# A change to a kernel

A Trainium2 kernel in raw Bass. Each change is traced through the code before it is run; then its result is given, and at the end why.

## The inputs

From the reference program:

~~~python
D_MODEL = 1024
BATCH = 1
SEQ = 256
DEPTH = 2
HEAD_DIM = 64
MIX_WIDTH = D_MODEL
GROUP_WIDTH = MIX_WIDTH // 2
N_HEADS = GROUP_WIDTH // HEAD_DIM
CONV_WIDTH = 31
MOBA_BLOCK = 256
MOBA_TOPK = 3
MOBA_Q_CHUNK = 32
NSA_KV_HEADS = 2
NSA_KV_WIDTH = NSA_KV_HEADS * HEAD_DIM
NSA_CMP_LEN = 32
NSA_CMP_STRIDE = 16
NSA_CMP_HIDDEN = 256
NSA_SEL_BLOCK = 64
NSA_TOPN = 16
NSA_WINDOW = 512
NSA_Q_CHUNK = 64
NSA_FORCE = 1e4
SWA_KV_HEADS = 2
SWA_KV_WIDTH = SWA_KV_HEADS * HEAD_DIM
SWA_WINDOW = 128
BAND_Q_BLOCK = 128
EPS = 1e-6
NEG = -1e30
TINY = 1e-30
EVEN_SIZES = (GROUP_WIDTH, GROUP_WIDTH, GROUP_WIDTH, GROUP_WIDTH, GROUP_WIDTH, GROUP_WIDTH, GROUP_WIDTH)
ODD_SIZES = (GROUP_WIDTH, NSA_KV_WIDTH, NSA_KV_WIDTH, NSA_KV_WIDTH, NSA_KV_WIDTH, NSA_KV_WIDTH,
             NSA_KV_WIDTH, 3 * N_HEADS, GROUP_WIDTH, GROUP_WIDTH, SWA_KV_WIDTH, SWA_KV_WIDTH, GROUP_WIDTH)
EVEN_IN = sum(EVEN_SIZES)
ODD_IN = sum(ODD_SIZES)
DEPTH_2 = 1
RET_HEADS = 4
RET_DK = 256
def setup_inputs(seed=0):
    out = dict(first_inputs(seed))
    for name, value in second_inputs(seed + 1).items():
        if name != "x":
            out[name + "_2"] = value
    return out
def setup_inputs(seed=0):
    import zlib
    import numpy as np
    out = dict(_drawn_inputs(seed))
    spreads = {}
    factors = {'norm_g': 4.363,
     'a_conv_b': 3.586,
     'a_ln_g': 8.0,
     'a_ln_b': 8.0,
     'b_qnorm_g': 8.0,
     'b_knorm_g': 8.0,
     'c_qnorm_g': 8.0,
     'c_knorm_cmp_g': 8.0,
     'c_knorm_slc_g': 8.0,
     'c_knorm_win_g': 8.0,
     'c_pos_k': 8.0,
     'c_pos_v': 35.793,
     'c_k_b1': 8.0,
     'c_k_b2': 37.169,
     'c_v_b1': 35.309,
     'c_v_b2': 22.521,
     'd_qnorm_g': 8.0,
     'd_knorm_g': 8.0,
     'd_sinks': 41.216,
     'norm1_g_2': 5.464,
     'ret_gn_g_2': 37.312,
     'ret_gn_b_2': 36.731,
     'norm2_g_2': 17.156,
     'norm_f_g_2': 24.008,
     'rel_bias_2': 27.355}
    for name, (base, spread) in spreads.items():
        noise = np.random.default_rng([zlib.crc32(name.encode()), seed]).standard_normal(out[name].shape)
        drawn = base * np.exp(spread * noise) if base else spread * noise
        out[name] = jnp.asarray(drawn.astype(out[name].dtype))
    for name, factor in factors.items():
        out[name] = (out[name] * factor).astype(out[name].dtype)
    return out
~~~

## The kernel

This version passes the check below. Parts that the changes do not touch are left out, as marked.

~~~python
import numpy as np
import concourse.bass as bass
from concourse import mybir
from contextlib import ExitStack
F32 = mybir.dt.float32
F32R = mybir.dt.float32r
ALU = mybir.AluOpType
ACT = mybir.ActivationFunctionType
AX = mybir.AxisListType
P = 128
S = 256
TT = S // P
D = 1024
KD = D // P
GW = 512
HD = 64
# ... lines 17 to 25 left out
NRAW = 4
NHI = 3
# ... lines 28 to 38 left out
OD_ONE = dict(kcvc=((512, 256),), kskw=((768, P), (1024, P)), vsvw=((896, P), (1152, P)), vdgt=((2456, P), (1280, 24)),
              kd=((2328, P),))
IN2 = dict(rq=0, rk=1024, rv=2048, rg=4096, ga=10752, gb=11776)
IN2_ATT = 6144
PAIRED = ("qc0", "qc1", "qd0", "qd1", "zc0", "zc1", "zd0", "zd1")
RET_FILL = [x.split() for x in ("aq0_0 aq0_1", "ak0_0 ak0_1", "aq1_0 aq1_1", "ak1_0", "ak1_1", "aq2_0 aq2_1", "av0", "av1", "av2")]
BEFORE_NORM = dict(x1=("kcvc", "kskw"), x2=("ak2_0", "ak2_1"), x3=("f1_0", "f1_1"))
# ... lines 46 to 53 stand in the diff
ADA_FIRST = ("ad2a", "ad2b", "ad3a", "ad3b")
ADA_VECTOR = ("ad4a", "ad5a", "ad4b", "ad5b", "ad6a", "ad7a", "ad6b", "ad7b")
ADA_LATE = tuple(f"ad{g}{x}" for g in range(8, 12) for x in "ab")
BRANCHES = ["wr0"] + [f"wa{i}" for i in range(4)] + [f"wr{i}" for i in range(1, 4)]
def fills_of(fill):
    return list(dict.fromkeys(x.split(".")[0] for items in fill for x in items if x != "/" and x[1] != ":"))
def late(items):
    return [x for x in items if x[:2] == "L:"]
def prompt(items):
    return [x[2:] for x in items if x[:2] == "E:"]
# ... lines 64 to 66 left out
def group_plan():
    own = lambda names: [(n, [n]) for n in names]
    parts_of = lambda n: [f"{n}a", f"{n}b"] if n[:2] == "ad" else list(ADA_FIRST) if n == "modA" else [n]
# ... lines 70 to 92 left out
PLAN = group_plan()
GROUPS = [g for g, _ in PLAN]
GROUP_AT = {n: i for i, n in enumerate(GROUPS)}
UNITS_OF = dict(PLAN)
WEIGHTS = list(dict.fromkeys(u for _, us in PLAN for u in us))
WEIGHT_AT = {n: i for i, n in enumerate(WEIGHTS)}
LAST_READ = {u: max(i for i, (_, us) in enumerate(PLAN) if u in us) for u in WEIGHTS}
BANKED = [g for g in GROUPS if f"{g}:1" not in GROUP_AT and g not in BEFORE_NORM["x2"] + BEFORE_NORM["x3"]]
FILL_AT = {n: i for i, n in enumerate(BANKED)}
TWO = {"zb0", "zc0", "sp_kd", "wo1_0", "wo1_1", *fills_of(FILL_B), *fills_of(FILL_CD)}
def take_banks():
    bank, uses, last, count = {}, {}, {}, {}
    for n, g in enumerate(BANKED):
        b = min(range(2 if g in TWO else NPP), key=lambda x: last.get(x, -1))
        bank[g], uses[g] = b, count.get(b, 0)
        last[b], count[b] = n, uses[g] + 1
    return bank, uses
# ... lines 110 to 116 stand in the diff
    if u in OD_ONE:
        return 8, sum(n for _, n in OD_ONE[u])
    if u[:2] in ("wr", "f2"):
        return 16, 128
    return (4, 512) if u[:2] in ("wa", "ad", "rv", "av") else (8, 256)
def take_slots(units, slots_of):
    at, before, last = [], [], {}
    for n, u in enumerate(units):
        at.append(min(slots_of(n, u), key=lambda x: last.get(x, -1)))
        before.append(last.get(at[-1]))
        last[at[-1]] = n
    return at, before
RAW_MORE, HI_MORE = ("wr1a", "f1_0"), ("wa1", "wr1a")
EARLY = [NRAW + 2 + i for i in range(3)]
ALONE = {u: NRAW + 5 + i % 5 for i, u in enumerate(ADA_VECTOR)}
ALONE.update((u, NRAW + 9) for u in ADA_LATE)
ALONE.update((u, NRAW + 10 + i % 2) for i, u in enumerate(ADA_FIRST))
def raw_slots_of(n, u):
    if u in ALONE:
# ... lines 136 to 150 stand in the diff
            LOADS.remove(_u)
        LOADS.insert(LOADS.index(_before), _u)
def loads_after():
    out, most = {}, -1
    for u in LOADS:
        before = RAW_BEFORE[WEIGHT_AT[u]]
        if u in ADA_FIRST:
            most = max(most, GROUP_AT[FIRST_AFTER[ADA_FIRST.index(u)]])
        elif u in ADA_LATE:
            most = max(most, GROUP_AT[LATE_AFTER[ADA_LATE.index(u)]])
        elif u in ADA_VECTOR:
            at = ADA_VECTOR.index(u)
            most = max(most, GROUP_AT["wo1_3" if at < 4 else "rq0" if at == 4 else "rk3"])
        elif before is not None:
            most = max(most, LAST_READ[WEIGHTS[before]])
        elif u in RAW_MORE:
            most = max(most, GROUP_AT["wr0"] - 1 if u == RAW_MORE[0] else GROUP_AT["wr3"])
# ... lines 168 to 207 left out
UNITS = attention_units()
# ... lines 209 to 211 left out
    return sum(key_tiles(i) for i in range(u))
PART = {p: [u for u in range(len(UNITS)) if UNITS[u][0] == p] for p in "bcda"}
STEPS_TO = {p: UNITS[PART[p][-1]][1] + 1 for p in "bcda"}
# ... lines 215 to 222 left out
def mixer_kernel(nc, a, out):
    ctx = ExitStack()
    with ctx:
        sems = {}
        def sem(name):
            if name not in sems:
                sems[name] = ctx.enter_context(nc.semaphore(name))
            return sems[name]
# ... lines 231 to 287 left out
        L = 12288
# ... lines 289 to 301 left out
        yT1 = place(L + 4232, KD, S)
# ... lines 303 to 357 left out
        raw_in = [sem(f"raw_in{i}") for i in range(NRAW + 12)]
        hi_ready, lo_ready = sem("hi_ready"), sem("lo_ready")
        bank_free = [sem(f"bank_free{i}") for i in range(NPP)]
        proj_ready = sem("proj_ready")
# ... lines 362 to 371 left out
        pv_ready, po_free = sem("pv_ready"), sem("po_free")
        y_hi, y_ready = sem("y_hi"), sem("y_ready")
# ... lines 374 to 416 left out
        def _(sp):
# ... lines 418 to 421 left out
            for u in LOADS[1:]:
                n = WEIGHT_AT[u]
                before = RAW_BEFORE[n]
                if u in ADA_FIRST:
                    at = ADA_FIRST.index(u)
                    if at == 0:
                        sp.wait_ge(y_ready, 4)
                    elif at == 1:
                        sp.wait_ge(proj_ready, GROUP_AT["kskw"] + 1)
                    else:
                        sp.wait_ge(sem("first_used"), 2 * at - 2)
                elif u in ADA_LATE:
                    if u == ADA_LATE[0]:
                        sp.wait_ge(sem("ada_used"), 5)
                    else:
                        sp.wait_ge(sem("late_used"), 2 * ADA_LATE.index(u))
                elif u in ADA_VECTOR:
                    at = ADA_VECTOR.index(u)
                    if at < 4:
                        sp.wait_ge(po_free, STEPS_TO["d"])
                    elif at == 4:
                        sp.wait_ge(h_ready, KD * (STREAM["x2"] + 1))
                    else:
                        sp.wait_ge(sem("ada_used"), at - 4)
                elif before is not None:
                    sp.wait_ge(proj_ready, LAST_READ[WEIGHTS[before]] + 1)
                elif u == RAW_MORE[0]:
                    sp.wait_ge(po_free, STEPS_TO["a"])
                elif u == RAW_MORE[1]:
                    sp.wait_ge(proj_ready, GROUP_AT["wr3"] + 1)
# ... lines 452 to 466 left out
                if u == "rq3":
                    sp.wait_ge(proj_ready, GROUP_AT[BEFORE_NORM["x2"][1]] + 1)
# ... lines 469 to 483 left out
        def _(pool):
            def low(u):
                n, m = WEIGHT_AT[u], SPLIT_AT[u]
                kt, w = unit_shape(u)
                pool.wait_ge(hi_ready, m + 1)
                for i in range(4):
                    at = slice(kt * w // 4 * i, kt * w // 4 * (i + 1))
                    nc.gpsimd.tensor_tensor(lo_slots[RAW_AT[n]][:, at], raw_slots[RAW_AT[n]][:, at],
                                            hi_slots[HI_AT[m]][:, at].bitcast(F32), ALU.subtract).then_inc(lo_ready, 1)
            for u in SPLIT:
                if u == "bk1":
                    for k in range(KD):
# ... lines 496 to 502 stand in the diff
        @block.tensor
        def _(pe):
            state = dict(filled=0, norm=0, head=0, stream=0, lo=-1)
            def begin(name):
                assert state["filled"] <= FILL_AT[name] < state["filled"] + NPP, name
# ... lines 508 to 510 left out
            def end(last):
                last.then_inc(proj_ready, 1)
                state["filled"] += 1
            def weight(u):
                n, m = WEIGHT_AT[u], SPLIT_AT[u]
                kt, w = unit_shape(u)
                pe.wait_ge(lo_ready, 4 * m + 2)
                return cut(hi_slots[HI_AT[m]][:, 0:kt * w], w), cut(lo_slots[RAW_AT[n]][:, 0:kt * w], w)
            def second_half(u, k):
                if k == unit_shape(u)[0] // 2 and state["lo"] < SPLIT_AT[u]:
                    pe.wait_ge(lo_ready, 4 * SPLIT_AT[u] + 4)
# ... lines 522 to 527 left out
            def plain(name, src, wait=None, ks=range(KD), fresh=True, done=True):
                b = begin(name) if fresh else bank(name)
                u = UNITS_OF[name][0]
                w = whole(u)
                n = unit_shape(u)[1] // P
                todo = [(k, j) for k in ks for j in range(n)] if wait else [(k, j) for j in range(n) for k in ks]
                for i, (k, j) in enumerate(todo):
                    if wait and j == 0:
                        wait(k)
                    first = fresh and (k == ks[0] if not wait else i == 0)
                    last = nc.tensor.matmul(b[:, S * j:S * j + S], w[:, k, P * j:P * j + P], src[:, k, :], start=first,
                                            stop=done and (k == ks[-1] if not wait else i == len(todo) - 1))
                if done:
                    end(last)
            def features(name, hi, lo, chunks, wait=None):
# ... lines 543 to 548 left out
                by_k = wait is not None and name[:2] not in ("wr", "f2")
                if by_k:
                    todo.sort(key=lambda x: x[1])
                for i, (j, k, whi, wlo, u, in_unit) in enumerate(todo):
                    first = i == 0 or not by_k and todo[i - 1][0] != j
                    stop = i == len(todo) - 1 or not by_k and todo[i + 1][0] != j
                    if wait is not None and (todo[i - 1][1] != k if by_k and i else j == 0):
                        wait(k)
# ... lines 557 to 564 left out
            def project(name, fresh=None):
                wait = None if fresh is None else lambda k: pe.wait_ge(h_ready, KD * fresh + k + 1)
                u = UNITS_OF[name][0]
                if u not in SPLIT_AT:
                    return plain(name, h_zero, wait)
                features(name, *h_parts, [[(u, P * j, 0)] for j in range(unit_shape(u)[1] // P)], wait)
            def two_units(names, stretches, pair=None, done=True):
                pair = pair or dict(banks=[None, None])
                for stretch in stretches:
                    ks, products, wait = stretch
                    final = done and stretch is stretches[-1]
                    for i, name in enumerate(names):
                        u = UNITS_OF[name][0]
                        fresh = pair["banks"][i] is None
                        if fresh:
                            pair["banks"][i] = begin(name)
                        w = weight(u)
                        for k in ks:
                            if i == 0:
                                wait(k)
                            for j in range(2):
                                for low, part in products:
                                    if low:
                                        second_half(u, k)
                                    last = nc.tensor.matmul(pair["banks"][i][:, S * j:S * j + S], w[low][:, k, P * j:P * j + P],
                                                            parts[:, part, k, :], start=fresh,
                                                            stop=final and (k, j, (low, part)) == (ks[-1], 1, products[-1]))
                                    fresh = False
                        if final:
                            end(last)
                return pair
            every = ((0, 0), (1, 0), (0, 1))
            def convolved(lo, hi):
                return [((2 * c, 2 * c + 1), every, lambda k, n=n: pe.wait_ge(y_ready, n + 1)) for n, c in enumerate(Y_ORDER) if lo <= n < hi]
            def split_tokens(name, n, fresh=None):
                b = begin(name)
                whi, wlo = weight(name)
                for t in range(TT):
                    for k in range(KD):
                        if t == 0 and fresh is not None:
                            pe.wait_ge(h_ready, KD * fresh + k + 1)
# ... lines 606 to 611 left out
            def token_rows(name, middle=None):
                banks = [None] * TT
                for half in "ab":
# ... lines 615 to 627 left out
                    if half == "a":
                        last.then_inc(proj_ready, 1)
# ... lines 630 to 686 left out
            def scores(u):
# ... lines 688 to 693 left out
                    for group in key_groups("kd" if part == "d" else "kskw"):
# ... lines 695 to 702 left out
                else:
                    q = dict(b=bqT, c=qcT, d=qdT)[part]
                    for bi in range(2):
                        for f in range(2):
                            lo, b = HD * f, 2 * at + bi
# ... lines 708 to 716 left out
            def transposes(u, r):
# ... lines 718 to 720 left out
                before = rounds_before(u) + r - (part != "a")
                if before > 0:
                    pe.wait_ge(pt_ready, before)
# ... lines 724 to 728 left out
            def mix(u):
                part, step, br, last_br, at, qt, n = UNITS[u]
                if step == STEPS_TO["b"]:
                    pe.wait_ge(sem("first_flipped"), len(ADA_FIRST) // 2)
                pe.wait_ge(pt_ready, rounds_before(u + 1))
                if step:
                    pe.wait_ge(po_free, step)
# ... lines 736 to 757 left out
            def token_sums(chunks, done):
                for c in range(4):
                    last = nc.tensor.matmul(st[:, 0:S], ones[:], chunks[:, c, :], start=c == 0, stop=c == 3)
                last.then_inc(sem(done), 1)
            def between(name):
                if name == "N:kd":
                    spread("sp_kd", 0, 1, "kd")
                elif name[:2] == "ad":
                    ada(name)
                elif name == "modA":
                    pe.wait_ge(sem("ada_cols"), ADA_ONE // 4)
                    mod_columns(name, fold, ada_cols, 0, ADA_ONE)
                elif name == "B:wo0":
# ... lines 771 to 777 stand in the diff
                elif name == "L:sq":
                    pe.wait_ge(sem("ln_sq"), 1)
                    token_sums(cut(wide[:, 1024:2048], S), "ln_sum")
                elif "." in name:
# ... lines 782 to 789 stand in the diff
                dst = b[:, 2 * c:2 * c + S]
                src = h_one if src is None and name not in SPLIT_AT else src
                if src is not None:
                    w = whole(name)
# ... lines 794 to 804 left out
            def attention(units, fill, begun=0):
                for u in units[begun:2]:
                    scores(u)
                for i, u in enumerate(units):
                    if i + 2 < len(units):
                        scores(units[i + 2])
                    before, after = around(fill[i])
# ... lines 812 to 821 left out
            def narrow_attention(units, fill):
                for i, u in enumerate(units):
                    if i and i + 2 < len(units):
                        scores(units[i + 2])
                    for r in range(key_tiles(u)):
                        transposes(u, r)
                    if not i:
                        scores(units[2])
                    if i and UNITS[u - 1][3]:
                        mix(u - 1)
                    for name in fill[i]:
                        between(name)
                mix(units[-1])
# ... lines 835 to 891 left out
            pe.wait_ge(*evacuated("bv1"))
            pe.wait_ge(*evacuated(last_in(2, "zb0")))
            narrow_attention(PART["b"], FILL_B)
            def gained_products(name, i, ks):
# ... lines 896 to 900 left out
                for k in ks:
                    if i == 0:
                        pe.wait_ge(sem("gain_parts"), gain_parts_of(name, k))
                    for j in range(2):
# ... lines 905 to 907 left out
                        hi, lo = parts_at[:, 0, k, 0:n], parts_at[:, 1, k, 0:n]
# ... lines 909 to 912 left out
                if ks[-1] == KD - 1:
                    if name == "x1":
                        end(last)
                    else:
                        last.then_inc(proj_ready, 1)
            def around_norm(name, part=None):
                n = NORM_AT[name]
                assert n == state["norm"]
                if part is not None:
                    pe.wait_ge(sc_free, PART[part][-1] + 1)
                    pe.wait_ge(pt_ready, rounds_before(PART[part][-1] + 1))
                    pe.wait_ge(po_free, STEPS_TO[part])
                gained_products(name, 0, range(6))
                pe.wait_ge(norm_done, n)
                pe.wait_ge(sem("sq_total"), pairs_before(name) + 1)
                column_sums(0, True, True).then_inc(norm_sum, 1)
                state["norm"] += 1
# ... lines 930 to 936 stand in the diff
                elif i > 1:
                    project(f"wo0_{i}")
            for i in range(4):
                convolved_product(i)
            around_norm("x1")
            split_tokens("vsvw", 2 * P, 1)
            head_sums("kskw")
            project("qc0")
            spread("sp_ks", 0, 1, "kskw")
            spread("sp_kw", 1, 1, "kskw")
            project("qc1")
            head_sums("qc0")
            split_tokens("vdgt", P + 24)
            head_sums("qc1")
# ... lines 951 to 984 left out
            project("kd")
            head_sums("qd1")
# ... lines 987 to 993 left out
            scores(PART["c"][0])
            chunk("zc0", "0")
            head_sums("kd")
            scores(PART["c"][1])
            chunk("zc0", "1")
            pe.wait_ge(*evacuated("vsvw"))
            pe.wait_ge(*evacuated("vdgt"))
            pe.wait_ge(*evacuated("vc2"))
# ... lines 1002 to 1011 stand in the diff
            for name in [f"rq{i}" for i in range(4)] + [f"rk{i}" for i in range(4)]:
                project(name, 2 if name == "rq0" else None)
            for i in range(RH):
                token_rows(f"rv{i}")
            def dilated_fill(names):
                for name in names:
                    if name[1] == "v":
                        token_rows(name)
                    else:
                        project(name)
            for h in range(RH):
# ... lines 1023 to 1049 left out
                if h == RH - 1:
                    pe.wait_ge(sem("late_fold_in"), 16)
                    pe.wait_ge(sem("late_table"), len(ADA_VECTOR) + len(ADA_LATE) >> 1)
                    mod_columns("modD", late_fold, late_table, 0, ADA - ADA_ONE)
                pe.wait_ge(sem("ret_normed"), 2 * h + 2)
                for half in range(2):
                    b = begin(f"rt{h}_{half}")
                    for j in range(2):
                        for t in range(TT):
                            c = P * (2 * half + j)
# ... lines 1060 to 1064 left out
            scores(PART["a"][0])
            token_rows("av2", lambda: scores(PART["a"][1]))
            for t in range(TT):
                pe.wait_ge(*evacuated(f"av2:{t}"))
            attention(PART["a"], FILL_A, 2)
# ... lines 1070 to 1083 stand in the diff
            for i in range(4):
                merged_product(i)
            around_norm("x3", "a")
            for i in range(2, 16):
                project(f"f1_{i}", 3 if i == 2 else None)
            for i in range(8):
                wait = (lambda k: pe.wait_ge(sem("hid_ready"), k // 2 + 1)) if i == 0 else None
                features(f"f2_{i}", hid_hi, hid_lo, [[(f"f2_{i}a", 0, 0), (f"f2_{i}b", 0, 16)]], wait)
                if i and i % 2 == 0:
                    stream_sums("xf", i // 2 - 1)
            stream_sums("xf", 3)
            stream_spread("xf")
            assert state["filled"] == len(BANKED) and state["norm"] == len(NORMS)
# ... lines 1097 to 1120 stand in the diff
                act.wait_ge(proj_ready, GROUP_AT[name] + 1)
                return bank(name)
            def copy_out(name, dst, fn=ACT.Copy, scale=1.0):
                b = ready(name)
                nc.scalar.activation(dst, b[:], fn, scale=scale).then_inc(free_of(name), 1)
            def copy_tokens(name, dst, n=256, fn=ACT.Copy):
                b = ready(name)
                nc.scalar.activation(dst, cut(b[:], S)[:, :, 0:n], fn).then_inc(free_of(name), 1)
            def head_squares(name, dst):
                w = NORM_W.get(name, 512)
                b = ready(name)
                act.wait_ge(norm_sum, NORM_AT[name])
                nc.scalar.activation(sq[:, 0:w], b[:, 0:w], ACT.Square).then_inc(norm_sq, 1)
                if name in Q_NORMS:
                    nc.scalar.activation(dst, b[:], ACT.Copy, scale=col(Q_GAIN[name[1] if name[0] == "q" else "b"])) \
# ... lines 1136 to 1138 left out
            def root(name):
# ... lines 1140 to 1143 left out
                if name in STREAM:
                    act.wait_ge(norm_sum, NORM_AT[name] + 1)
                    act.wait_ge(norm_done, NORM_AT[name])
                    nc.scalar.activation(stream_rstd, st[:, 0:4], ACT.Sqrt, bias=eps, scale=1.0 / D).then_inc(norm_sqrt, 1)
# ... lines 1148 to 1151 left out
            def table(fn):
                nc.scalar.activation(stat[:, 2, 19:20], ones[:, 0:1], fn).then_inc(sem("table"), 1)
                state["table"] = state.get("table", 0) + 1
                act.wait_ge(sem("table"), state["table"])
            def stream_squares(lo, hi, after):
                act.wait_ge(*(evacuated(after) if isinstance(after, str) else after))
                nc.scalar.activation(wide[:, S * lo:S * hi], fl(xT[:, lo:hi]), ACT.Square).then_inc(stream_sq, 1)
# ... lines 1159 to 1181 left out
            def transposed_out(u, rounds):
                part, step, br, last_br, at, qt, n = UNITS[u]
                m = 3 if part == "a" else 4
                for r in rounds:
                    act.wait_ge(tr_ready, rounds_before(u) + r + 1)
                    old = step if part == "c" or "c" in (UNITS[max(u - 1, 0)][0], UNITS[max(u - 2, 0)][0]) else step - 1
                    if old > 0:
                        act.wait_ge(pv_ready, old)
# ... lines 1190 to 1192 left out
                    nc.scalar.activation(pT(u, br, r)[0:w, 0:m, :], cut(transposed(u, r)[0:w, 0:P * m], P), ACT.Copy).then_inc(pt_ready, 1)
            two = lambda t, i: fl(t[:, 2 * i:2 * i + 2])
            hi_of = lambda i: fl(parts[:, 0, 2 * i:2 * i + 2])
            def between(name):
                if name[0] == "z":
# ... lines 1198 to 1204 stand in the diff
                elif name == "L:var":
                    act.wait_ge(sem("ln_var"), 1)
                    nc.scalar.activation(rstd[:, 0:S], rstd[:, 0:S], ACT.Sqrt).then_inc(sem("ln_sqrt"), 1)
                elif name == "L:scale":
                    convolved_high(Y_ORDER[0])
                    copy_out("za1", tmp[:, 1], fn=ACT.Silu)
                    act.wait_ge(sem("ln_scaled"), 1)
                    for c in range(4):
                        if c == 3:
                            convolved_high(Y_ORDER[1])
                        nc.scalar.activation(wide[:, 1024 + S * c:1024 + S * c + S], yT0[:, c, :], ACT.Silu, bias=col("a_ln_b", c),
                                             scale=col("a_ln_g", c)).then_inc(sem("ln_silu"), 1)
                elif name[:2] == "rg":
                    i = int(name[2])
                    if i >= 2:
                        act.wait_ge(sem("rg_done"), i - 1)
                    copy_out(name, tmp[:, i % 2], fn=ACT.Silu)
# ... lines 1222 to 1227 stand in the diff
            def attention(units, fill, begun=0):
                for u in units[begun:1]:
                    exps(u)
                for i, u in enumerate(units):
                    before, after = around(fill[i])
                    for name in before + after:
                        if name[1] != ":":
                            passing(name.split(".")[0])
                    if i + 1 < len(units):
                        exps(units[i + 1])
                    for name in before:
# ... lines 1239 to 1243 left out
                    if UNITS[u][0] == "a":
                        operand_high([(yret_piece(j), yretT[:, 2 * j:2 * j + 2], [(sem("rg_done"), j + 1), (sc_ready, PART["a"][2 * (j // AG) + 1] + 1)])
                                      for j in YRET_AFTER.get(i, ())])
            def narrow_attention(units, fill):
                exps(units[0])
                for i, u in enumerate(units):
                    for name in prompt(fill[i]):
                        between(name)
                    if i + 1 < len(units):
                        exps(units[i + 1])
                    transposed_out(u, range(key_tiles(u)))
                    for name in late(fill[i]):
                        between(name)
                    for name in fill[i]:
                        if name[1] != ":":
                            passing(name.split(".")[0])
            def operand_high(pieces):
                for i, (dst, src, wait) in enumerate(pieces):
                    for w in wait:
                        act.wait_ge(*w)
                    nc.scalar.activation(dst, src, ACT.Copy).then_inc(y_hi, 1)
# ... lines 1265 to 1297 left out
            def output_parts(layer, stream, gain, shift):
                hi, before = x_gain[stream][:, 0], 4 * layer
                if layer:
                    act.wait_ge(sem("gain_ready"), layer)
                if layer < 2:
                    act.wait_ge(pv_ready, STEPS_TO["d" if layer else "b"])
                else:
                    act.wait_ge(proj_ready, GROUP_AT["wr3"] + 1)
# ... lines 1306 to 1308 left out
                for i in range(4):
                    name = f"wo{layer}_{i}"
                    passing(name)
                    act.wait_ge(sem("x_in_bank"), before + i + 1)
# ... lines 1313 to 1329 left out
            act.wait_ge(*evacuated("kcvc"))
# ... lines 1331 to 1334 left out
            act.wait_ge(*evacuated("kskw"))
            act.wait_ge(norm_sum, NORM_AT["kskw"])
            nc.scalar.activation(sq[:, 0:512], arena[:, L + 2048:L + 2560], ACT.Square).then_inc(norm_sq, 1)
            values = cut(ready("vsvw")[:], S)
            nc.scalar.activation(vs, values[:, :, 0:P], ACT.Copy).then_inc(sem("vs_ready"), 1)
            nc.scalar.activation(vw, values[:, :, P:2 * P], ACT.Copy).then_inc(free_of("vsvw"), 1)
# ... lines 1341 to 1347 left out
            nc.scalar.activation(gates, b[:, :, P:P + 24], ACT.Sigmoid).then_inc(free_of("vdgt"), 1)
# ... lines 1349 to 1357 left out
            head_squares("qd0", fl(qdT[:, 0:2]))
            hidden_silu(0, "hTk", "c_k_b1")
            hidden_copy(1, "hidv")
            b = ready("kc2", False)
# ... lines 1362 to 1366 left out
            head_squares("qd1", fl(qdT[:, 2:4]))
            table(ACT.Sqrt)
            root("qd0")
            root("cmp")
            head_squares("kd", kdT)
            root("qd1")
# ... lines 1373 to 1378 stand in the diff
            for name in [f"rq{i}" for i in range(4)] + [f"rk{i}" for i in range(4)]:
                passing(name)
                if name == "rq0":
                    for i in range(2):
# ... lines 1383 to 1386 left out
            for i in range(RH):
                passing(f"rv{i}")
                for t in range(TT):
                    copy_out(f"rv{i}:{t}", rv[:, t, RDV * i:RDV * i + RDV])
            def dilated_out(names):
                for name in names:
                    g, i = int(name[2]), int(name[-1])
                    if name[1] == "v":
                        passing(name)
                        for t in range(TT):
                            copy_out(f"{name}:{t}", av[:, g, t, :])
                    else:
                        copy_out(name, (aqT if name[1] == "q" else akT)[:, g, 512 * i:512 * i + 512],
                                 scale=P ** -0.5 if name[1] == "q" else 1.0)
            act.wait_ge(sem("ada_used"), len(ADA_VECTOR))
            for h in range(RH):
# ... lines 1403 to 1408 left out
                for half in range(2):
# ... lines 1410 to 1414 left out
                    last.then_inc(free_of(f"rt{h}_{half}"), 1)
# ... lines 1416 to 1419 left out
            merged_high = lambda pieces: operand_high([(hi_of(i), two(mT, i), [(sem("merged"), i + 1)]) for i in pieces])
# ... lines 1421 to 1428 left out
            def gained(k):
                nc.scalar.activation(h32[:, k, :], xT[:, k, :], ACT.Copy, scale=col("norm_f_g_2", k)).then_inc(sem("x_gained"), 1)
            for i in range(16):
# ... lines 1432 to 1438 left out
                else:
                    act.wait_ge(sem("hid_ready"), i - 1)
                    nc.scalar.activation(tmp[:, i % 2], ready(f"f1_{i}")[:], ACT.Relu).then_inc(sem("hid_relu"), 1)
                    act.wait_ge(*evacuated(f"f1_{i}"))
                src = tmp[:, i] if i < 2 else sc[i % 2][:]
                nc.scalar.activation(two(hid_hi, i), src, ACT.Square if i < 2 else ACT.Copy).then_inc(sem("hid_high"), 1)
# ... lines 1445 to 1456 left out
        def _(dve):
            own = Steps(dve, "dve_step")
            V = nc.vector
            def ready(name):
                dve.wait_ge(proj_ready, GROUP_AT[name] + 1)
                return bank(name)
# ... lines 1463 to 1479 left out
            def stream_norm(name, gain, shift=None, pair=None):
                n = STREAM[name]
                full = lambda k: h_one[:, k, :] if n == 1 else wide[:, S * k:S * k + S]
                def low(k):
                    dve.wait_ge(h_hi, KD * (n - 1) + k + 1)
                    h, hi = full(k), parts[:, 0, k, :].bitcast(F32)
                    if shift is None:
                        V.tensor_tensor(parts[:, 1, k, :], h, hi, ALU.subtract).then_inc(h_ready, 1)
# ... lines 1488 to 1504 left out
                if pair is not None:
                    own.did(V.tensor_copy(rstd[:, 0:S], spread))
                    own.settle()
                    for i in range(2):
                        if n == 1:
                            V.tensor_tensor(cut(pair(i), S), cut(ready(BEFORE_NORM[name][i])[:], S), rstd[:, 0:S].unsqueeze(1).broadcast_to([P, 2, S]),
                                            ALU.mult).then_inc(free_of(BEFORE_NORM[name][i]), 1)
# ... lines 1512 to 1593 left out
            def mixed_out(u):
                part, step, br, last_br, at, qt, n = UNITS[u]
                dve.wait_ge(pv_ready, step + 1)
                if part == "a":
                    hi, lo = att_hi[:, at, P * qt:P * qt + P], att_lo[:, at, P * qt:P * qt + P]
                    own.did(V.tensor_copy(hi, po[:, 0:P]))
                    own.settle()
                    V.tensor_tensor(lo, po[:, 0:P], hi.bitcast(F32), ALU.subtract).then_inc(po_free, 1)
# ... lines 1602 to 1606 left out
                V.scalar_tensor_tensor(y, cut(po[:, 0:S], P), 0.5, y, ALU.mult, ALU.mult).then_inc(po_free, 1)
            def gate_out(name):
                state["gates"] = state.get("gates", 0) + 1
                assert half_gates()[state["gates"] - 1] == name
                dve.wait_ge(sem("z_tanh"), state["gates"])
# ... lines 1612 to 1615 left out
            def ada_out(name):
                g = int(name[2:])
                V.transpose(ada_flip, ready(name)[:]).then_inc(free_of(name), 1)
# ... lines 1619 to 1621 left out
                dve.wait_ge(sem("ada_cols"), state["cols"])
            def mod_out(name, lo, hi):
                b = cut(ready(name)[:, 0:4 * (hi - lo)], 4)
                for c in range(4):
                    rows = slice(HROW * c, HROW * c + HROW)
                    ins = V.tensor_tensor(mod[rows, lo:hi], b[rows, :, c], col("b_ada_2", lo, hi - lo)[rows], ALU.add)
# ... lines 1628 to 1632 left out
            def between(name):
                if name[:2] == "ad":
                    ada_out(name)
                elif name == "modA":
                    mod_out(name, 0, ADA_ONE)
                    V.scalar_tensor_tensor(gain1[:], mod[:, 8:16], 1.0, col("norm1_g_2", 0, 8), ALU.add, ALU.mult) \
                        .then_inc(sem("gain_ready"), 1)
                elif name[0] == "z":
# ... lines 1641 to 1646 stand in the diff
                    own.settle()
                    V.tensor_tensor(y_a, y_a, every(rstd[:, 0:S]), ALU.subtract).then_inc(sem("ln_centred"), 1)
                elif name == "L:var":
                    dve.wait_ge(sem("ln_sum"), 1)
                    dve.wait_ge(sem("ln_centred"), 1)
                    V.tensor_scalar(rstd[:, 0:S], st[:, 0:S], 1.0 / GW, EPS, ALU.mult, ALU.add).then_inc(sem("ln_var"), 1)
                elif name == "L:scale":
# ... lines 1654 to 1656 left out
                    V.tensor_tensor(y_a, y_a, every(rstd[:, 0:S]), ALU.mult).then_inc(sem("ln_scaled"), 1)
# ... lines 1658 to 1663 left out
            two = lambda t, i: fl(t[:, 2 * i:2 * i + 2])
            state = dict(y=0)
# ... lines 1666 to 1679 left out
            every = lambda ap: ap.unsqueeze(1).broadcast_to([P, 4, S])
            y_a = yT0[:, 0:4]
            def narrow_attention(units, fill, begun=0, ending=lambda: None):
                for u in units[0:2] if not begun else ():
                    score_max(u)
                for i, u in enumerate(units):
                    if i or not begun:
                        normalise(u)
                    for name in prompt(fill[i]):
                        between(name)
                    if i >= 2 and UNITS[units[i - 2]][3]:
                        mixed_out(units[i - 2])
                    if i + 2 < len(units):
                        score_max(units[i + 2])
                    for name in late(fill[i]):
                        between(name)
                if UNITS[units[-2]][3]:
                    mixed_out(units[-2])
                ending()
                mixed_out(units[-1])
            def operand_low(pieces):
                for dst, src, hi in pieces:
                    state["y"] += 1
                    dve.wait_ge(y_hi, state["y"])
                    V.tensor_tensor(dst, src, hi.bitcast(F32), ALU.subtract).then_inc(y_ready, 1)
            def parts_low(src, pieces=range(4)):
                operand_low([(two(parts[:, 1], i), two(src, i), two(parts[:, 0], i)) for i in pieces])
# ... lines 1707 to 1729 left out
            for name, dst in (("uv0", u_val[:, 0:2]), ("ug0", cut(tmp[:, 0], S))):
                V.tensor_tensor(dst, cut(ready(name)[:], S), rows, ALU.mult).then_inc(free_of(name), 1)
# ... lines 1732 to 1778 left out
            def conv_end():
                parts_low(yT0, Y_ORDER[:1])
                for c in range(2):
# ... lines 1782 to 1784 left out
                    if c == 0:
                        V.scalar_tensor_tensor(two(yT0, c), y, 0.5, tmp[:, c], ALU.mult, ALU.mult).then_inc(sem("y_a_ready"), 1)
                        parts_low(yT0, Y_ORDER[1:2])
                    else:
                        V.tensor_tensor(two(yT0, c), y, tmp[:, c], ALU.mult).then_inc(sem("y_a_ready"), 1)
# ... lines 1790 to 1826 left out
            def pair_out(name, i, dst):
                dve.wait_ge(proj_ready, GROUP_AT[BEFORE_NORM[name][i]] + 1)
# ... lines 1829 to 1856 left out
            def first_half(j):
                half_rows(ADA_FIRST, j, silu_c, po, sem("first_used"))
# ... lines 1859 to 1861 left out
            def late_half(j):
                half_rows(ADA_LATE, j, late_silu, st, sem("late_used"))
# ... lines 1864 to 1885 left out
            for name in ("qc0", "qc1", "qd0"):
# ... lines 1887 to 1892 left out
            b = ready("vc2")
            V.tensor_tensor(vcn[0:NCMP, :], b[0:NCMP, 0:P], vb2, ALU.add).then_inc(free_of("vc2"), 1)
            variance("qd1")
            head_norm_end("qd1", "qd1", None, None)
            dve.wait_ge(*evacuated("vdgt"))
            dve.wait_ge(const_in, 16 * 2)
            score_max(PART["c"][0])
            variance("kd")
# ... lines 1901 to 1907 stand in the diff
            dve.wait_ge(rot_in, 32)
            both = lambda ap: ap.unsqueeze(1).broadcast_to([P, 2, S])
            for c, dst in (("rq", rqT), ("rk", rkT)):
                for h in range(RH):
                    b = ready(f"{c}{h}")
# ... lines 1913 to 1950 left out
            for h in range(RH):
# ... lines 1952 to 1964 left out
                for t, src in enumerate((pt, po)):
# ... lines 1966 to 1968 left out
                    if h and t == 0:
                        dve.wait_ge(proj_ready, GROUP_AT[f"rt{h - 1}_1"] + 1)
# ... lines 1971 to 1980 left out
            for name in BRANCHES:
# ... lines 1982 to 1987 left out
                V.tensor_tensor(two(dst, i), b[:], two(gate, i), ALU.mult).then_inc(free_of(name), 1)
                if name != "wr0" and (name[1] == "r" or i == 0):
                    dve.wait_ge(*evacuated(f"wa{i}"))
                    dve.wait_ge(*evacuated(f"wr{i}"))
                    V.tensor_tensor(two(mT, i), two(mT, i), two(gbT, i), ALU.add).then_inc(sem("merged"), 1)
# ... lines 1993 to 2003 left out
            for i in range(16):
# ... lines 2005 to 2015 left out
                V.tensor_tensor(two(hid_lo, i), square, two(hid_hi, i).bitcast(F32), ALU.subtract).then_inc(sem("hid_ready"), 1)
            for k in range(KD):
                gated(xT[:, k, :], ready(f"f2_{k}")[:, 0:S], k, 40).then_inc(free_of(f"f2_{k}"), 1)
# ... lines 2019 to 2124 left out
~~~

## The check

Each version is built for the chip and then run in the instruction-level simulator with its race detector on. The run must end, and the outputs must be finite and agree with the reference within bounds. A version can fail by a data race, a semaphore race, a deadlock, NaN or inf, wrong values, a read of memory that it has not written, or a refusal by the build. The simulator fills memory that was never written with NaN and refuses most reads of bytes that still belong to an earlier tile.

## Change 1, to the kernel above

~~~diff
--- before.py
+++ after.py
@@ -46,8 +46,9 @@
 XW, XSTEP = S + 2, S + 16
 FILL_B = [x.split() for x in ("zb1 ad0 L:mean E:zb0", "za0 L:sq E:zb1 E:ad0 L:centre", "za1 E:za0 L:var", "ad1 B:wo0 L:scale")]
 FILL_CD = [x.split() for x in (
-    "N:kd E:zc0", "zc1.0 E:kd", "zc1.1", "E:zc1", "modA zd0.0.0", "zd0.0.1 E:modA", "", "zd0.1", "zd1.0 E:zd0", "", "zd1.1.0",
-    "zd1.1.1", "", "H:wo1_0 E:zd1", "H:wo1_1", "")]
+    "N:kd E:zc0 L:hi_zd0", "zc1.0 E:kd", "zc1.1 L:hi_zd1", "E:zc1 L:hi_wo1_0", "modA zd0.0.0", "zd0.0.1 E:modA L:hi_wo1_1", "",
+    "zd0.1", "zd1.0 E:zd0 L:hi_wo1_2", "", "zd1.1.0", "zd1.1.1", "L:y0 L:hi_wo1_3", "H:0 E:zd1 L:y1", "H:1", "")]
+PLACED = ("zd0", "zd1", *(f"wo1_{i}" for i in range(4)))
 HEAD_B, HEAD_CD = ["bv1", "sp_bk1", "zb0"], ["vc2", "zc0", "sp_kd"]
 GATED = [f"rg{i}" for i in range(8)] + [f"ga{i}" for i in range(4)] + [f"gb{i}" for i in range(4)]
 FILL_A = [[GATED[2 * i], "/", GATED[2 * i + 1]] for i in range(8)]
@@ -110,7 +111,7 @@
 BANK_OF, USES = take_banks()
 def last_in(b, group):
     return [g for g in BANKED[:FILL_AT[group]] if BANK_OF[g] == b][-1]
-SPLIT_SOON = ["bq1", "bk0", "bk1", "bv0", "bv1", "zb0", "zb1", "za0", "za1"] + [f"wo0_{i}" for i in range(4)] + ["kcvc", "kskw", "vsvw", "qc0", "qc1", "vdgt", "qd0", "qd1", "kd"]
+SPLIT_SOON = ["bq1", "bk0", "bk1", "bv0", "bv1", "zb0", "zb1", "za0", "za1"] + [f"wo0_{i}" for i in range(4)] + ["kcvc", "kskw", "vsvw", "qc0", "qc1", "vdgt", "qd0", "qd1", "kd", "zc1", *PLACED]
 SPLIT = [u for u in WEIGHTS if u in SPLIT_SOON or WEIGHT_AT[u] >= WEIGHT_AT["ak2_0"] and u[:2] != "ad"]
 SPLIT_AT = {n: i for i, n in enumerate(SPLIT)}
 def unit_shape(u):
@@ -136,15 +137,16 @@
         return [ALONE[u]]
     if n >= WEIGHT_AT["ak2_0"] and u in SPLIT_AT:
         return range(NRAW + sum(n >= WEIGHT_AT[start] for start in RAW_MORE))
-    return EARLY if n >= WEIGHT_AT["wo1_0"] else [*range(NRAW), *EARLY]
+    return [*range(NRAW), *EARLY]
 RAW_AT, RAW_BEFORE = take_slots(WEIGHTS, raw_slots_of)
-HI_AT, HI_BEFORE = take_slots(SPLIT, lambda n, u: range(NHI + sum(n >= SPLIT_AT[start] for start in HI_MORE)))
+SHARED_HI = SPLIT[SPLIT_AT["wo1_0"]:SPLIT_AT["ak2_1"] + 1]
+HI_AT, HI_BEFORE = take_slots(SPLIT, lambda n, u: [*range(NHI), NHI + 1] if u in SHARED_HI else range(NHI + sum(n >= SPLIT_AT[start] for start in HI_MORE)))
 LATE_BEFORE = ("rv3b", "ak0_1", "aq1_1", "ak1_1", "aq2_0", "av0b", "av1a", "av1b")
 LATE_AFTER = ("rk3", "rv3:1", "aq0_0", "ak0_0", "aq1_0", "ak1_0", "ak1_1", "aq2_0")
 FIRST_BEFORE = ("ck0", "qd0", "cv1", "qd1")
 FIRST_AFTER = ("wo0_3", "kskw", "qc0", "qc1")
 LOADS = [u for u in WEIGHTS if u not in ADA_FIRST + ADA_VECTOR + ADA_LATE]
-for _us, _before in ((BEFORE_NORM["x2"], "wo1_2"), (("rq0",), "wo1_3"), *(((u,), before) for u, before in zip(ADA_FIRST, FIRST_BEFORE)), *(((u,), before) for u, before in zip(ADA_LATE, LATE_BEFORE)),
+for _us, _before in (*(((u,), before) for u, before in zip(ADA_FIRST, FIRST_BEFORE)), *(((u,), before) for u, before in zip(ADA_LATE, LATE_BEFORE)),
                      *(((u,), before) for u, before in zip(ADA_VECTOR, ("rk0", "rk1", "rk2", "rk3", "rv0a", "rv2a", "rv2b", "rv3a")))):
     for _u in _us:
         if _u in LOADS:
@@ -496,7 +498,7 @@
                         pool.wait_ge(sem("h0_high"), k + 1)
                         nc.gpsimd.tensor_tensor(parts[:, 1, k, :], h_zero[:, k, :], parts[:, 0, k, :].bitcast(F32), ALU.subtract) \
                             .then_inc(sem("h0_low"), 1)
-                if u == "ak2_0":
+                if u == "zc1":
                     pool.wait_ge(proj_ready, GROUP_AT["hidv"] + 1)
                     nc.gpsimd.memset(probT[:, 0:512], 0.0).then_inc(sem("cmp_zero"), 1)
                 low(u)
@@ -771,7 +773,8 @@
                     pe.wait_ge(pt_ready, rounds_before(PART["b"][-1] + 1))
                     state["pair"] = two_units(("wo0_0", "wo0_1"), convolved(0, 1), done=False)
                 elif name[:2] == "H:":
-                    output_half(name[2:], 0, yT1, y_of)
+                    n = int(name[2:])
+                    state["pair"] = two_units(("wo1_0", "wo1_1"), gathered(n, n + 1), state["pair"] if n else None, done=False)
                 elif name == "L:mean":
                     pe.wait_ge(sem("conv_done"), 1)
                     token_sums(yT0[:, 0:4], "ln_mean")
@@ -782,8 +785,8 @@
                     chunk(*name.split("."))
                 elif name[1] != ":":
                     project(name)
-            def output_half(name, half, y, piece):
-                plain(name, y, piece, range(KD // 2 * half, KD // 2 * (half + 1)), fresh=half == 0, done=half == 1)
+            def gathered(lo, hi):
+                return [((2 * n, 2 * n + 1), every, lambda k, n=n: pe.wait_ge(y_ready, 4 + n + 1)) for n in range(lo, hi)]
             def chunk(name, j, half=None, src=None):
                 ks = range(KD) if half is None else range(4 * int(half), 4 * int(half) + 4)
                 b, c = begin(name) if j == "0" and ks[0] == 0 else bank(name), P * int(j)
@@ -930,7 +933,6 @@
                 gained_products(name, 0, range(6, KD))
                 stream_spread(name)
                 gained_products(name, 1, range(KD))
-            y_of = lambda k: pe.wait_ge(po_free, STEPS_TO["b"] + 2 * (k // 2) + 2) if k % 2 == 0 else None
             def convolved_product(i):
                 if i == 0:
                     two_units(("wo0_0", "wo0_1"), convolved(1, 4), state["pair"])
@@ -1002,10 +1004,10 @@
             pe.wait_ge(*evacuated(last_in(2, "zc0")))
             narrow_attention(PART["c"] + PART["d"], FILL_CD)
             def product(i):
-                if i < 2:
-                    output_half(f"wo1_{i}", 1, yT1, y_of)
-                else:
-                    plain(f"wo1_{i}", yT1)
+                if i == 0:
+                    two_units(("wo1_0", "wo1_1"), gathered(2, 4), state["pair"])
+                elif i > 1:
+                    project(f"wo1_{i}")
             for i in range(4):
                 product(i)
             around_norm("x2", "d")
@@ -1070,14 +1072,14 @@
             for name in BRANCHES:
                 i = int(name[2])
                 if name[1] == "r":
-                    wait = (lambda k: pe.wait_ge(y_ready, 4 + k // 2 + 1)) if i == 0 else None
+                    wait = (lambda k: pe.wait_ge(y_ready, 8 + k // 2 + 1)) if i == 0 else None
                     features(name, None, yret_lo, [[(f"{name}{x}", 0, 0)] for x in "ab"], wait)
                 else:
                     pe.wait_ge(po_free, STEPS_TO["a"])
                     features(name, att_hi, att_lo, [[(f"wa{i // 2}", 256 * (i % 2) + P * j, 0)] for j in range(2)])
             def merged_product(i):
                 if i == 0:
-                    ready = lambda k: pe.wait_ge(y_ready, 12 + k // 2 + 1)
+                    ready = lambda k: pe.wait_ge(y_ready, 16 + k // 2 + 1)
                     two_units(("wo2_0", "wo2_1"), [(range(6), every, ready), (range(6, KD), every, ready)])
                 elif i > 1:
                     features(f"wo2_{i}", *h_parts, [[(f"wo2_{i}", P * j, 0)] for j in range(2)])
@@ -1097,24 +1099,28 @@
         @block.scalar
         def _(act):
             state = dict(hi=0)
-            def passing(name, most=len(SPLIT)):
-                while state["hi"] < min(len(SPLIT), most):
+            def passing(name, placed=None):
+                while state["hi"] < len(SPLIT):
                     m = state["hi"]
                     v = SPLIT[m]
                     n = WEIGHT_AT[v]
-                    old = GROUP_AT["wr0"] - 1 if v in HI_MORE else -1 if HI_BEFORE[m] is None else LAST_READ[SPLIT[HI_BEFORE[m]]]
+                    if v in PLACED and v != placed:
+                        break
+                    old = GROUP_AT["wr0"] - 1 if v in HI_MORE else GROUP_AT["zc0"] if v == SHARED_HI[0] else -1 if HI_BEFORE[m] is None else LAST_READ[SPLIT[HI_BEFORE[m]]]
                     loaded = LOADED_AFTER[v] + (v != "kskw") if v in SPLIT_SOON else max(LOADED_AFTER[v], GROUP_AT["wo1_0"] - 1)
-                    if max(old, loaded) >= GROUP_AT[name]:
+                    if placed is None and max(old, loaded) >= GROUP_AT[name]:
                         break
                     kt, w = unit_shape(v)
-                    if HI_BEFORE[m] is not None:
-                        act.wait_ge(proj_ready, LAST_READ[SPLIT[HI_BEFORE[m]]] + 1)
-                    elif v in HI_MORE:
+                    if v in HI_MORE:
                         act.wait_ge(po_free, STEPS_TO["a"])
+                    elif old >= 0:
+                        act.wait_ge(proj_ready, old + 1)
                     act.wait_ge(raw_in[RAW_AT[n]], raw_target(n))
                     nc.scalar.activation(hi_slots[HI_AT[m]][:, 0:kt * w], raw_slots[RAW_AT[n]][:, 0:kt * w], ACT.Copy) \
                         .then_inc(hi_ready, 1)
                     state["hi"] += 1
+                    if placed is not None:
+                        break
             def ready(name, ahead=True):
                 if ahead:
                     passing(name)
@@ -1198,7 +1204,11 @@
                     i = int(name[2])
                     dst = tmp[:, i] if name[1] == "a" else \
                         fl((yT0 if name[1] == "b" else yT1)[:, (0 if name[1] == "c" else 4) + 2 * i:][:, 0:2])
-                    nc.scalar.activation(dst, ready(name)[:], ACT.Tanh, scale=0.5).then_inc(sem("z_tanh"), 1)
+                    nc.scalar.activation(dst, ready(name, name not in PLACED)[:], ACT.Tanh, scale=0.5).then_inc(sem("z_tanh"), 1)
+                elif name[:5] == "L:hi_":
+                    passing(name[5:], name[5:])
+                elif name[:3] == "L:y":
+                    gathered_high(int(name[3:]))
                 elif name == "L:centre":
                     act.wait_ge(sem("ln_centred"), 1)
                     nc.scalar.activation(wide[:, 1024:2048], fl(yT0[:, 0:4]), ACT.Square).then_inc(sem("ln_sq"), 1)
@@ -1222,6 +1232,8 @@
                 elif name[0] == "g":
                     i = int(name[2])
                     copy_out(name, fl((gaT if name[1] == "a" else gbT)[:, 2 * i:2 * i + 2]), fn=ACT.Sigmoid)
+            def gathered_high(n):
+                operand_high([(hi_of(n), two(yT1, n), [(proj_ready, GROUP_AT["zd1"] + 1), (po_free, STEPS_TO["b"] + 2 * n + 2)])])
             def convolved_high(c):
                 made = (sem("y_a_ready"), c + 1) if c < 2 else (po_free, 2 * c - 2)
                 operand_high([(hi_of(c), two(yT0, c), [(proj_ready, GROUP_AT["za1"] + 1), made])])
@@ -1373,6 +1385,8 @@
             root("kd")
             table(ACT.Exp)
             narrow_attention(PART["c"] + PART["d"], FILL_CD)
+            for n in (2, 3):
+                gathered_high(n)
             table(ACT.Sqrt)
             output_parts(1, "x2", gain1, 0)
             high_parts("x2", 0)
@@ -1641,6 +1655,8 @@
                     gate_out(name)
                 elif name == "kd":
                     keys_out("sp_kd", "kd", kdT, "d_knorm_g")
+                elif name[:3] == "L:y":
+                    parts_low(yT1, [int(name[3:])])
                 elif name == "L:centre":
                     dve.wait_ge(sem("ln_mean"), 1)
                     own.did(V.tensor_scalar(rstd[:, 0:S], st[:, 0:S], 1.0 / GW, None, ALU.mult))
@@ -1901,7 +1917,8 @@
             head_norm_end("kd", "kd", None, None)
             score_max(PART["c"][1])
             normalise(PART["c"][0])
-            narrow_attention(PART["c"] + PART["d"], FILL_CD, 1)
+            narrow_attention(PART["c"] + PART["d"], FILL_CD, 1, lambda: parts_low(yT1, [2]))
+            parts_low(yT1, [3])
             shift_low("x2", 0)
             residual(1)
             stream_norm("x2", gain1[:], shift=0, pair=lambda i: akT[:, 2, 512 * i:512 * i + 512])
~~~

### Trace

1. The hunks, in order.
- Fill lists: `L:hi_*`, `L:y0`, `L:y1`, `H:0` and `H:1` are placed among the 16 units of parts c and d. `PLACED` names six weights.
- `SPLIT_SOON` gains zc1, zd0, zd1 and wo1_0..3.
- Raw slots for the wo1 units widen to `[*range(NRAW), *EARLY]`. `SHARED_HI` gets hi slots 0, 1, 2 and 4. The load moves of ak2 and rq0 go.
- Pool: the `probT` memset moves from ak2_0 to zc1.
- PE: `H:` uses `two_units` with `gathered`, `output_half` and `y_of` go, and `product` changes. The `y_ready` targets for wr0 and wo2 rise by 4.
- ACT: `passing` gets `placed`, and `gathered_high` is added.
- DVE: `L:y` calls `parts_low(yT1, ...)`, and there is an `ending` callback.

2. Tokens. On PE, "L:hi_zd0" matches none of the printed branches: it has no dot and its second character is a colon. "H:0" gives n=0. On ACT, `name[:5] == "L:hi_"` and `name[:3] == "L:y"` are distinct. `fills_of` drops everything with a colon, so BANKED is unchanged. Each list still has 16 entries: seven on the first line with the empty string, nine on the second.

3. Hi slots. NHI is 3. Before wo1_0 the three slots rotate, so zc1, zd0 and zd1 occupy all three. wo1_0 finds slot 4 unused. wo1_1 takes zc1's slot, wo1_2 zd0's, wo1_3 zd1's, ak2_0 slot 4 and ak2_1 wo1_1's. Later wa1 takes slot 3 (still unused). wr1a chooses from 0..4; slot 4 was last used at ak2_0, the oldest, so it is chosen. wr1a waits `po_free` for STEPS_TO["a"], after ak2_0's last read. The `v in HI_MORE` test now comes first, which is needed since HI_BEFORE for wr1a is no longer None.

4. What lies under slot 4? wo1_0 waits for GROUP_AT["zc0"]. The placement line is left out. The printed use fits `h_one`: `chunk` reads `h_one` only when the name is not in SPLIT_AT, and with zc1, zd0 and zd1 split, zc0 is the last such chunk. The wait is thus a plausible and deliberate one, though not proved by printed lines.

5. Does each placed call convert the named unit? `passing("zd0","zd0")` converts whatever is at `state["hi"]` unless it is a different PLACED unit. If zc1 were still pending at fill 0, it would be taken instead, and zd0 would be stranded. ACT's fill 0 first does E:zc0, so `passing("zc0")` runs. zc1 passes there if its hi predecessor, three split units earlier (among qd0, qd1 and kd), and its loaded mark plus 1 lie below zc0. The hi predecessor is a projection issued before zc0 on PE. The loaded mark depends on a raw slot seven units back and on ADA_FIRST's marks up to qc1, which are earlier than zc0. The exact PLAN is left out, so this is likely but not certain.

6. Placed waits against PE progress, by unit index i.
- zd0 at 0 and zd1 at 2 wait for head projections, already issued.
- wo1_0 at 3 waits for zc0, done before the loop.
- wo1_1 at 5 waits for zc1, which ends in PE's fill 2.
- wo1_2 at 8 waits for zd0, which ends at `zd0.1` in fill 7.
- wo1_3 at 12 waits for zd1, which ends in fill 11.
PE first needs zd0 at fill 4, zd1 at fill 8, and wo1_0 and wo1_1 at fill 13. No wait points forward. Pool does `low` in SPLIT order, the order of conversion, so `4*m+2` counts stay right.

7. Raw slots. Seven slots in rotation: each wo1 unit reuses a slot of a unit about seven back, up to zc0 for wo1_3. SP waits `LAST_READ[before] + 1`, and that last PE reader read the lo half of the same slot, hence after ACT and Pool read the raw. ak2_0 picks the oldest of 0..3. ak2 and rq0 need no moving ahead in LOADS now, and later loads keep their computed waits.

8. The `parts` buffer. ACT's `gathered_high(n)` overwrites `parts[:,0,2n:2n+2]` after proj_ready for zd1, the last projection from h parts. DVE's `operand_low` writes the low half after y_hi, which follows that wait. The source: piece 0 waits po_free b+2. Twelve c units in four steps, three branches each, fit four 2-step pieces with the four d units; this is the same count that the removed `y_of` used. The increment sits on the write of y itself, so the data has landed.

9. Deadlock around the y pieces. Piece 0 at i=12: its mix steps are long done; ACT incs y_hi to 5, DVE matches `state["y"]`=5, y_ready becomes 5, and H:0 on PE at 13 waits 5. Piece 1 at i=13 needs po_free b+4. That is `mixed_out(11)` on DVE in iteration 13, before its late list; PE issued mix(11) in iteration 12. ACT reaches L:y1 after `transposed_out(13)`, whose transposes PE issued before H:0. H:1 at i=14 waits 6. No cycle.

10. The end. DVE iteration 15 does mixed_out(13), giving b+6. ACT's `gathered_high(2)` proceeds after its loop. DVE then does mixed_out(14), `ending` waits y_hi 7, then mixed_out(15), then piece 3. PE's mix(15) needs po_free from mixed_out(14), which precedes `ending`. `product(0)` waits y_ready 7 and 8, after mix(15) was issued. It closes.

11. PSUM. `begin` at H:0 opens wo1_0 and wo1_1 in the two low banks. Zd1's bank is freed by ACT's prompt E:zd1 in iteration 13, ahead of anything that waits on H:0. Only the first matmul of each bank has start; the j=1 columns then overwrite with clear bits, as the Trainium skill's PSUM page describes. `state["pair"]` holds the banks, so later stretches add. Only the last stretch calls `end`, for both names.

12. `project("wo1_2")` takes the split path with `h_parts`, with y_ready already at 8. ak2_0 is converted by `passing("wo1_1")`: its old mark is wo1_0, below wo1_1; ak2_1 follows at wo1_2. Both precede `gained_products`.

13. Counts. Four new y_ready increments: wr0 moves from 4 to 8 as base and the merged pieces from 12 to 16. ADA_FIRST waits 4, still the wo0 total. The memset on Pool waits for hidv and comes before zc1's `low`. PE groups up to hidv do not need zc1's low half, so no cycle forms.

14. Weighing. The riskiest new access is wo1_0's copy into hi slot 4, closed by the zc0 wait if slot 4 lies on `h_one`. The next is the dependence on zc1 being converted before fill 0, where a miss would be a deadlock. Both rest partly on lines left out, and the printed lines point the good way. Forecast: the version passes.

Verdict before the run: it passes the check (chance of passing: 72 in 100).

### Result

The version passed the check. It also gave the right result on a Trainium2 chip.

## Why change 1 passed

A near version deadlocked:

~~~text
DeadlockException: Deadlock detected!
simulate(): machine quiescent with 23 timeline(s) still parked — deadlock:
  core 0 I-10478: parked on SemWait { wait: SyncWait { sync_type: semaphore, id: 146, ant_name: Some("y_hi"), wait_mode: sem_ge_imm, wait_value: Some(6), wait_reg: None }, receive_overhead_ns: 7 }
  core 0 I-179: parked on SemWait { wait: SyncWait { sync_type: semaphore, id: 121, ant_name: Some("proj_ready"), wait_mode: sem_ge_imm, wait_value: Some(52), wait_reg: None }, receive_overhead_ns: 0 }
[cut]
~~~

From that version to this one:

~~~diff
--- before.py
+++ after.py
@@ -48,5 +48,5 @@
 FILL_CD = [x.split() for x in (
     "N:kd E:zc0 L:hi_zd0", "zc1.0 E:kd", "zc1.1 L:hi_zd1", "E:zc1 L:hi_wo1_0", "modA zd0.0.0", "zd0.0.1 E:modA L:hi_wo1_1", "",
-    "zd0.1", "zd1.0 E:zd0 L:hi_wo1_2", "", "zd1.1.0", "zd1.1.1", "L:y0 L:y1 L:hi_wo1_3", "H:0 E:zd1", "H:1", "")]
+    "zd0.1", "zd1.0 E:zd0 L:hi_wo1_2", "", "zd1.1.0", "zd1.1.1", "L:y0 L:hi_wo1_3", "H:0 E:zd1 L:y1", "H:1", "")]
 PLACED = ("zd0", "zd1", *(f"wo1_{i}" for i in range(4)))
 HEAD_B, HEAD_CD = ["bv1", "sp_bk1", "zb0"], ["vc2", "zc0", "sp_kd"]
~~~

The tightest point is the order of the second operand piece across ACT and DVE. `gathered_high(1)` waits for `po_free` at `STEPS_TO["b"] + 4`. With parts c and d taking eight steps, the increment comes from `mixed_out(units[11])`, which DVE's `mixed_out(units[i - 2])` reaches only at i = 13.

In this version "H:0 E:zd1 L:y1" is entry 13. DVE handles late names after that `mixed_out`, so its wait for `y_hi` 6 comes after the increment that ACT needs. ACT then copies the high half and DVE goes on.

The near version had "L:y0 L:y1 L:hi_wo1_3" in entry 12. There DVE reaches `parts_low(yT1, [1])` before iteration 13 and waits for `y_hi` 6. ACT cannot make that sixth increment until `po_free` reaches the value that DVE would give one iteration later. The first parked wait in the message is exactly `y_hi`, value 6: four convolved pieces, then y0, then y1. The message names no engine, and the `proj_ready` 52 wait is likely a consequence.

The rule comes from the code: a late DVE item in iteration i may depend on `mixed_out` of unit i - 2 at the latest. The unit table is left out; the removed `y_of` counts and the message fit four c steps and four d steps.

The trace in hindsight. Step 9 decided it: it placed `po_free` b+4 in "`mixed_out(11)` on DVE in iteration 13, before its late list", the very order that the near version lacked.

Step 7 is false in "that last PE reader read the lo half of the same slot" for zc0: zc0 is not split, so PE reads it through `whole(name)`. The `proj_ready` wait still covers it.

Step 11 is false in "freed by ACT's prompt E:zd1": that activation increments `z_tanh`; DVE's `gate_out` waits for it, and the line that frees the bank is left out.

Steps 4, 5 and 7 rested on left-out placements, plan and load marks, and step 8 on the left-out unit table. The pass shows no fault for this version from the doubts in steps 4 and 5.

To carry over. When work is hung on entries of a fill list that several engines walk, check for each entry that the engine which makes the increment it needs reaches that point of its loop before its own wait on the same entry, counting any lag such as `units[i - 2]`.
